# A change to a kernel

A Trainium2 kernel in Tile. Each change is traced through the code before it is run; then its result is given, and at the end why.

## The inputs

From the reference program:

~~~python
D_MODEL = 1024
BATCH = 1
SEQ = 1024
DEPTH = 2
CTX_LEN = 256
GRID_W = 64
N_MIXERS = 3
ROPE_BASE = 10000.0
EPS = 1e-6
BLOCK = 128
A_HEADS = 16
A_KV_HEADS = 4
A_GROUP = A_HEADS // A_KV_HEADS
A_HEAD_DIM = D_MODEL // A_HEADS
A_WIDTH = A_HEADS * A_HEAD_DIM
A_KV_WIDTH = A_KV_HEADS * A_HEAD_DIM
A_IN = 2 * A_WIDTH + 2 * A_KV_WIDTH
WINDOW = 128
B_HEADS = 16
B_NOPE = 64
B_ROPE = 32
B_V = 64
B_Q_LORA = D_MODEL // 2
B_KV_LORA = D_MODEL // 4
B_WIDTH = B_HEADS * B_V
B_IN = B_Q_LORA + B_KV_LORA + B_ROPE + B_WIDTH
C_INNER = 2 * D_MODEL
C_HEAD_DIM = 64
C_HEADS = C_INNER // C_HEAD_DIM
C_GROUPS = 4
C_HPG = C_HEADS // C_GROUPS
C_STATE = 128
C_CONV_K = 3
C_CHUNK = 128
C_CONV_DIM = C_INNER + 2 * C_GROUPS * C_STATE
C_IN = C_INNER + C_CONV_DIM + 2 * C_HEADS
DT_MIN = 1e-3
DT_MAX = 1e-1
kernel_name = "hybrid_interleaved_swa_mla_ssd_prefix_ctx"
F32 = jnp.float32
_drawn_inputs = setup_inputs
def setup_inputs(seed: int = 0) -> dict:
    key = jax.random.key(seed)
    ks = iter(jax.random.split(key, 40))
    def nrm(shape, scale):
        return jax.random.normal(next(ks), shape, jnp.float32) * scale
    def gain(shape):
        return 1.0 + nrm(shape, 0.05)
    D = D_MODEL
    n_a, n_b, n_c = (len(range(k, DEPTH, N_MIXERS)) for k in range(N_MIXERS))
    dt_cols = jnp.where(jnp.arange(C_IN) >= C_INNER + C_CONV_DIM, 0.1, 1.0).astype(jnp.float32)
    dt0 = jnp.exp(jax.random.uniform(next(ks), (n_c, 2, C_HEADS), jnp.float32, math.log(DT_MIN), math.log(DT_MAX)))
    a_init = jax.random.uniform(next(ks), (n_c, 2, C_HEADS), jnp.float32, 1.0, 16.0)
    return {
        "x": nrm((BATCH, SEQ, D), 1.0),
        "c": nrm((BATCH, D), 1.0),
        "ctx": nrm((BATCH, CTX_LEN, D), 1.0),
        "c_ctx": nrm((D,), 1.0),
        "ada_w": nrm((DEPTH, D, 3 * D), 0.5 * D ** -0.5),
        "ada_b": nrm((DEPTH, 3 * D), 0.02),
        "norm_g": gain((DEPTH, D)),
        "final_g": gain((D,)),
        "a_w_in": nrm((n_a, D, A_IN), D ** -0.5),
        "a_sink": nrm((n_a, A_HEADS), 1.0),
        "a_w_out": nrm((n_a, A_WIDTH, D), A_WIDTH ** -0.5),
        "b_w_in": nrm((n_b, D, B_IN), D ** -0.5),
        "b_q_norm": gain((n_b, B_Q_LORA)),
        "b_w_uq": nrm((n_b, B_Q_LORA, B_HEADS * (B_NOPE + B_ROPE)), B_Q_LORA ** -0.5),
        "b_kv_norm": gain((n_b, B_KV_LORA)),
        "b_w_ukv": nrm((n_b, B_KV_LORA, B_HEADS * (B_NOPE + B_V)), B_KV_LORA ** -0.5),
        "b_w_out": nrm((n_b, B_WIDTH, D), B_WIDTH ** -0.5),
        "c_w_in": nrm((n_c, D, C_IN), D ** -0.5) * dt_cols,
        "c_conv_w": nrm((n_c, C_CONV_K, C_CONV_DIM), C_CONV_K ** -0.5),
        "c_conv_b": nrm((n_c, C_CONV_DIM), 0.02),
        "c_dt_bias": dt0 + jnp.log(-jnp.expm1(-dt0)),
        "c_a_log": jnp.log(a_init),
        "c_d": 1.0 + nrm((n_c, C_HEADS), 0.1),
        "c_norm": gain((n_c, C_INNER)),
        "c_w_out": nrm((n_c, C_INNER, D), C_INNER ** -0.5),
    }
def setup_inputs(seed=0):
    import zlib
    import numpy as np
    out = dict(_drawn_inputs(seed))
    spreads = {}
    factors = {'ctx': 4.702,
     'ada_b': 8.0,
     'norm_g': 8.0,
     'a_sink': 8.0,
     'b_q_norm': 8.0,
     'b_w_uq': 4.357,
     'b_kv_norm': 8.0}
    for name, (base, spread) in spreads.items():
        noise = np.random.default_rng([zlib.crc32(name.encode()), seed]).standard_normal(out[name].shape)
        drawn = base * np.exp(spread * noise) if base else spread * noise
        out[name] = __import__('jax').numpy.asarray(drawn.astype(out[name].dtype))
    for name, factor in factors.items():
        out[name] = (out[name] * factor).astype(out[name].dtype)
    return out
~~~

## The kernel

This version passes the check below. Parts that the changes do not touch are left out, as marked.

~~~python
from contextlib import ExitStack
import numpy as np
import concourse.bass as bass
import concourse.tile as tile
from concourse import mybir
from concourse._compat import with_exitstack
F32 = mybir.dt.float32
F32R = mybir.dt.float32r
BF16 = mybir.dt.bfloat16
AF = mybir.ActivationFunctionType
ALU = mybir.AluOpType
AX = mybir.AxisListType
PSUM = bass.MemoryType.PSUM
DRAM = bass.MemoryType.DRAM
D = 1024
SEQ = 1024
CTX = 256
TOK = SEQ + CTX
NT = TOK // 128
NP = TOK // 256
EPS = 1e-6
KB = 256
R_KB = 152
F_KB = 52
# ... lines 25 to 27 left out
class Ring:
    def __init__(self, arena, offs_kb, words):
        self.bufs = [arena[:, int(o * KB) : int(o * KB) + words] for o in offs_kb]
        self.i = 0
    def next(self):
        b = self.bufs[self.i % len(self.bufs)]
        self.i += 1
        return b
def shp(ap, *dims):
    n = 1
    for d in dims:
        n *= d
    ap = ap[:, 0:n]
    if len(dims) == 1:
        return ap
    names = "abcdefg"[: len(dims)]
    kw = {c: d for c, d in zip(names[1:], dims[1:])}
    return ap.rearrange("p (" + " ".join(names) + ") -> p " + " ".join(names), **kw)
@with_exitstack
def kernel_body(ctx: ExitStack, tc: tile.TileContext, t, out, dbg=None):
    nc = tc.nc
    dbg = dbg or {}
    cpool = ctx.enter_context(tc.tile_pool(name="cpool", bufs=1))
    dpool = ctx.enter_context(tc.tile_pool(name="dpool", bufs=1, space=DRAM))
    ppool = ctx.enter_context(tc.tile_pool(name="ppool", bufs=1, space=PSUM))
    PB = ppool.tile([128, 8, 512], F32, name="PB")
    R = cpool.tile([128, R_KB * KB], F32R, name="arena_r")
    F = cpool.tile([128, F_KB * KB], F32, name="arena_f")
    ident = cpool.tile([128, 128], F32, name="ident")
    small = cpool.tile([128, 512], F32, name="small")
    krF = cpool.tile([128, NT, 32], F32, name="krF")
    q0_d = dpool.tile([4, 2, 2, 64, NT, 2, 128], F32, name="q0_d")
    g0_d = dpool.tile([8, 128, TOK], F32, name="g0_d")
    x1_d = dpool.tile([TOK, D], F32, name="x1_d")
    qn_d = dpool.tile([8, 128, 2, SEQ], F32, name="qn_d")
    qr_d = dpool.tile([4, 128, 2, SEQ], F32, name="qr_d")
    g1_d = dpool.tile([8, 128, SEQ], F32, name="g1_d")
    og_d = dpool.tile([8, 128, SEQ], F32, name="og_d")
    gate_d = dpool.tile([2, 2, D], F32, name="gate_d")
    load = nc.sync.dma_start
    load2 = nc.scalar.dma_start
    def r_at(kb, *dims):
        n = int(np.prod(dims))
        return shp(R[:, int(kb * KB) : int(kb * KB) + n], *dims)
    def f_at(kb, *dims):
        n = int(np.prod(dims))
        return shp(F[:, int(kb * KB) : int(kb * KB) + n], *dims)
    _so = [0]
    def sm(n):
        o = _so[0]
        _so[0] += n
        assert _so[0] <= 512
        return small[:, o : o + n]
    class Banks:
        def __init__(self, *banks):
            self.banks = banks
            self.i = 0
        def __call__(self):
            b = self.banks[self.i % len(self.banks)]
            self.i += 1
            if isinstance(b, int):
                return PB[:, b, :]
            return PB[:, b[0] : b[0] + 2, :].rearrange("p a b -> p (a b)")
    pss = Banks(0, 1, 2, 3, 4, 5)
    pst = Banks(6, 7)
    def split(hi, lo, src, lo_eng=None):
        nc.scalar.copy(hi, src)
        (lo_eng or nc.vector).tensor_sub(lo, src, hi.bitcast(F32))
    def mm3(o, a, b, first, last):
        (ah, al), (bh, bl) = a, b
        nc.tensor.matmul(o, ah, bh, start=first, stop=False)
        nc.tensor.matmul(o, al, bh, start=False, stop=False)
        nc.tensor.matmul(o, ah, bl, start=False, stop=last)
    cc = sm(16)
    load(out=cc, in_=t["cc"])
# ... lines 103 to 109 left out
    const = sm(2)
# ... lines 111 to 116 left out
        load2(out=ident, in_=t["ident"])
        load2(out=adab, in_=t["adab_col"].rearrange("p (l j) -> p l j", l=2))
        load2(out=ng, in_=t["norm_g_col"].rearrange("p (l j) -> p l j", l=2))
        load2(out=nsink, in_=t["a_sink"].partition_broadcast(128))
# ... lines 121 to 136 left out
        load(out=x, in_=src)
# ... lines 138 to 154 left out
    def build_h(p, xt, hT, A, B, fast=False, ks=range(8)):
        w = 1 if p == 0 else 0
        for k in ks:
            nc.vector.tensor_scalar(xt[:, k, :], xt[:, k, :], A[:, k, w : w + 1], B[:, k, w : w + 1], ALU.mult, ALU.add)
            if k % 2:
                hi = hT[:, 0, k - 1 : k + 1, :]
                nc.scalar.copy(hi, xt[:, k - 1 : k + 1, :])
                eng = nc.vector if fast or k % 4 == 1 else nc.gpsimd
# ... lines 163 to 173 left out
    sm_ring8 = SmallRing(6, 8)
    def load_w(dst, src, stage, nk, n, lo_eng=None, col0=0, k0=0):
# ... lines 176 to 200 left out
    ev = Ring(F, [38, 40, 42, 44, 46], 512)
# ... lines 202 to 217 left out
        for _, fn in todo:
            fn()
    def fetch(bi):
        wt[bi] = r_at(wst[bi % 2], 2, 8, 256)
        src = w_in[:, blocks[bi] : blocks[bi] + 256].rearrange("(k p) n -> p k n", p=128)
        got = []
        def get(i):
            got.append(shp(stg.next(), 2, 256))
            load(out=got[i], in_=src[:, 2 * i : 2 * i + 2, :])
        def cut(i):
            ks = slice(2 * i, 2 * i + 2)
            split(wt[bi][:, 0, ks, :], wt[bi][:, 1, ks, :], got[i], nc.gpsimd)
        def second():
            cut(0)
            get(3)
            cut(1)
            cut(2)
        for i in range(3):
            get(i)
        later(1, second)
        later(2, lambda: cut(3))
    ada0 = AdaLN(0)
    ada1 = AdaLN(1)
    def ada_vec():
        stage = Ring(F, [14, 16, 18, 20], 512)
        acc = Ring(F, [22, 24, 26, 28], 512)
# ... lines 244 to 280 left out
        ps = pss()
# ... lines 282 to 309 left out
    def proj_t(bi, gp, c):
        W, c0 = wt[bi], blocks[bi]
        ps = PB[:, 4, :] if (bi, gp) == (9, 0) else pss()
# ... lines 313 to 379 left out
    rbr = Ring(F, [42, 47], 256)
# ... lines 381 to 391 left out
    psv = Banks(5)
    def load_wo(Wo, src, ring, engs):
        i = 0
        for k in range(8):
            for c in range(2):
                st = ring.next()
                load(out=st, in_=src[k * 128 : k * 128 + 128, c * 512 : c * 512 + 512])
                cs = slice(c * 512, c * 512 + 512)
                split(Wo[k][:, 0, cs], Wo[k][:, 1, cs], st, engs[i % len(engs)])
                i += 1
    ORDER = (2, 0, 3, 1, 4, 5, 6, 7, 8, 9)
    class UnitA:
# ... lines 404 to 423 left out
        def prep(self):
            ti, g = self.ti, self.g
            self.gt = shp(gr.next(), 2, 128)
            load(out=self.gt, in_=g0_d[2 * g : 2 * g + 2, :, ti * 128 : ti * 128 + 128].rearrange("c p n -> p c n"))
            self.mx, self.nm, self.den, self.esk = sm_ring(), sm_ring(), sm_ring(), sm_ring()
        def score(self, h):
            g, qT = self.g, self.qT
# ... lines 431 to 435 left out
            parts = [(nl, 256, 0, 0)]
            if nl:
                parts.append((0, nl, self.k0 * 128, (self.k0 - (self.ti - 1)) * 128))
            mx = None
            nm = self.nm[:, h : h + 1]
            for i, (po, n, ko, mo) in enumerate(parts):
                S = pss3()[:, 0:n]
# ... lines 443 to 445 left out
                mx = nm if i == len(parts) - 1 else self.mx[:, h : h + 1]
# ... lines 447 to 457 left out
        def post2(self):
            den = self.den
# ... lines 460 to 463 left out
        def T(self, ci):
            pt = shp(pst3(), 4, 128)
# ... lines 466 to 470 left out
        def PV(self, ci):
            if ci == 0:
                self.pv = psv()
            PT = self.PT.pop(ci)
            for s in range(2):
                nc.tensor.matmul(
                    self.pv, V[:, self.chunks[ci], self.g, :], PT[:, s],
                    start=ci == 0 and s == 0, stop=ci == self.m - 1 and s == 1,
                )
        def fin(self, og):
            self.og = og
            pvv = self.pv.rearrange("p (j e q) -> p j e q", j=2, e=2)
            o, o2 = shp(or1.next(), 2, 128), shp(or2.next(), 2, 128)
            for e, a, b in ((0, 0, 64), (1, 64, 0)):
                nc.scalar.copy(o[a : a + 64], pvv[b : b + 64, :, e, :])
                nc.scalar.copy(o2[a : a + 64], pvv[a : a + 64, :, e, :])
            self.o, self.o2 = o, o2
        def fin2(self, fast=False):
            g, og = self.g, self.og
            o, o2 = self.o, self.o2
            rt = shp(pst3(), 4, 128)
            for j in range(2):
                nc.tensor.transpose(rt[:, j, :], self.rb[:, j * 128 : j * 128 + 128], ident)
            rs = shp(rtr.next(), 2, 128)
            eng = nc.vector if fast else nc.gpsimd
            eng.tensor_add(o, o, o2)
            nc.vector.tensor_mul(rs, rt[:, 0:2, :], self.gt)
            eng.tensor_mul(o, o, rs)
            hi = og[:, 0, 2 * g : 2 * g + 2, :]
            eng.tensor_copy(hi, o)
            eng.tensor_sub(og[:, 1, 2 * g : 2 * g + 2, :], o, hi.bitcast(F32))
    def outproj(ti, og, last=False):
        x = xr0.next()
        load(out=x, in_=src0(ti))
        gate = gx if ti >= 2 else gc
        cs = [slice(c * 512, c * 512 + 512) for c in range(2)]
# ... lines 507 to 509 left out
        ps = [None, None]
        for c, ka, kb in order:
# ... lines 512 to 521 left out
        load(out=x1_d[ti * 128 : ti * 128 + 128, :], in_=x)
    units = [UnitA(ti, g) for ti in ORDER for g in range(4)]
    def wo_load():
# ... lines 525 to 527 left out
        for i in range(len(pieces) + 3):
            if i < len(pieces):
                k, cs = pieces[i]
# ... lines 531 to 533 left out
            if i >= 3:
                k, cs, st = staged.pop(0)
# ... lines 536 to 541 left out
    wo_fill = wo_load()
# ... lines 543 to 546 left out
        for _ in range(n):
# ... lines 548 to 555 left out
    parts = [(p, b) for h in range(2) for p in range(2) for b in (2 * h, 2 * h + 1)]
# ... lines 557 to 559 left out
    def ada_load(h, k):
        aw[h, k] = shp(awr.next(), 2, 512)
        src = t["ada_w"][0, k * 128 : k * 128 + 128, 0 : 2 * D].rearrange("p (a c) -> p a c", a=2)
        load(out=aw[h, k], in_=src[:, :, h * 512 : h * 512 + 512])
# ... lines 564 to 575 left out
        load(out=xn[i][0], in_=src0(i))
# ... lines 577 to 581 left out
    def scale(i, eng):
# ... lines 583 to 585 left out
        else:
            eng.tensor_scalar_mul(x, x, st[:, 2:3])
    def bank(g):
        return shp(PB[:, g % 4, :], 2, 256)
    def turn(g):
        p, b = parts[g]
        for kk in range(2):
            for j in range(2):
                c0 = (2 * b + kk) * 128
                nc.tensor.transpose(
                    bank(g)[:, kk, j * 128 : j * 128 + 128], xn[2 * p + j][0][:, c0 : c0 + 128], ident
                )
    def h_part(g):
        p, b = parts[g]
        w = 1 if p == 0 else 0
        hs[g] = shp(hr.next(), 2, 256)
        for kk in range(2):
            k = 2 * b + kk
            sa, sb = ada0.A[:, k, w : w + 1], ada0.B[:, k, w : w + 1]
            nc.vector.tensor_scalar(hs[g][:, kk], bank(g)[:, kk], sa, sb, ALU.mult, ALU.add)
        nc.scalar.copy(hT[p][:, 0, 2 * b : 2 * b + 2, :], hs[g])
    def h_low(g, eng):
        p, b = parts[g]
        ks = slice(2 * b, 2 * b + 2)
        eng.tensor_sub(hT[p][:, 1, ks, :], hs[g], hT[p][:, 0, ks, :].bitcast(F32))
    def v_part(g):
        p, b = parts[g]
        h, W = hT[p], wt[0]
        for j in range(2):
            js = slice(j * 128, j * 128 + 128)
            o = PB[:, 4 + p % 2, j * 256 : j * 256 + 256]
            for k in (2 * b, 2 * b + 1):
                mm3(o, [h[:, s, k, js] for s in range(2)], [W[:, s, k, :] for s in range(2)], k == j == 0, j == 1 and k == 7)
        if b == 3:
            o = PB[:, 4 + p % 2, :].rearrange("p (j h d) -> p j h d", j=2, h=4)
            vs = V[:, 2 * p : 2 * p + 2]
            for j in range(2):
                nc.scalar.copy(vs[:, j, :, 0:64], o[:, j])
            for j in range(2):
                nc.vector.tensor_sub(vs[:, j, :, 64:128], o[:, j], vs[:, j, :, 0:64].bitcast(F32))
    wt[0] = r_at(wst[0], 2, 8, 256)
    def w0_load(i):
        w0[i] = shp(w0r.next(), 2, 256)
        load(out=w0[i], in_=w_in[256 * i : 256 * i + 256, 1280:1536].rearrange("(k p) n -> p k n", p=128))
    def w0_cut(i):
        ks = slice(2 * i, 2 * i + 2)
        split(wt[0][:, 0, ks, :], wt[0][:, 1, ks, :], w0[i], nc.vector if i % 2 else nc.gpsimd)
# ... lines 633 to 653 left out
    for i in range(2):
        scale(i, nc.vector)
# ... lines 656 to 673 left out
    scale(2, nc.vector)
    h_part(1)
    scale(3, nc.vector)
# ... lines 677 to 705 left out
    for g in range(4, NG + 2):
# ... lines 707 to 711 left out
        if g == 5:
            scale(4, nc.vector)
            scale(5, nc.vector)
        if g in (7, 11):
            norm(g - 1 if g < 8 else 8)
        if g in (8, 12):
            norm(7 if g < 10 else 9)
            scale(6 if g < 10 else 8, nc.vector)
        if g in (9, 13):
            scale(7 if g < 10 else 9, nc.scalar)
# ... lines 722 to 725 left out
        if g == 7:
            next_item()
            fetch(1)
# ... lines 729 to 733 left out
        if g == 12:
            load(out=cosa, in_=t["cos_a"])
            load(out=sina, in_=t["sin_a"])
# ... lines 737 to 739 left out
    in_order = tc.manual_schedule()
    in_order.__enter__()
    for bi, gp, c in order:
        next_item()
        if bi + 1 < 10 and bi + 1 not in started:
            started.add(bi + 1)
            fetch(bi + 1)
        steps(ada_steps, 1 if gp and blocks[bi] < 1536 else 2)
        if (bi, gp, c) == (9, 2, 0):
            load2(out=mask, in_=t["mask"])
            load2(out=gx, in_=gate_d[0, 0, :].partition_broadcast(128))
            load2(out=gc, in_=gate_d[0, 1, :].partition_broadcast(128))
        if (bi, gp) == (8, 0):
            units[0].prep_q()
            units[0].prep()
            units[1].prep_q()
        if (bi, gp) == (9, 0):
            units[1].prep()
            units[2].prep_q()
            for h in range(4):
                units[0].score(h)
        r = proj_t(bi, gp, c)
# ... lines 762 to 764 left out
        if bi >= 8 and gp != 1:
            for _ in range(2):
                next(wo_fill, None)
    while due:
        next_item()
    in_order.__exit__(None, None, None)
    units[1].score(0)
    units[1].score(1)
    tq = iter([(u, c) for u in units for c in range(u.m)])
# ... lines 774 to 777 left out
    for _ in range(2):
        next_T()
    filler = iter(())
    og = None
    fins = []
    for ui, u in enumerate(units):
        if ui in (1, 2):
            next(wo_fill, None)
            next(wo_fill, None)
        if u.g == 0:
            og = shp(ogr.next(), 2, 8, 128)
            steps = 4 * u.m - 2
            done = 0
        nu = units[ui + 1] if ui + 1 < len(units) else None
        nnu = units[ui + 2] if ui + 2 < len(units) else None
        at = {}
        for h in range(2, 4):
            at.setdefault(min(h - 2, max(0, u.m - 3)), []).append(h)
        for ci in range(u.m):
            if nu:
                for h in at.get(ci, ()):
                    nu.score(h)
            if ci == 0:
                while fins:
                    fins.pop()()
                if nnu:
                    nnu.prep()
                if ui + 3 < len(units):
                    units[ui + 3].prep_q()
# ... lines 807 to 811 left out
            u.PV(ci)
# ... lines 813 to 816 left out
            if nnu:
                for h, at0 in enumerate((max(0, u.m - 3), u.m - 1)):
                    if ci == at0:
                        nnu.score(h)
# ... lines 821 to 823 left out
        u.fin(og)
        fins.append(u.fin2)
        if u.g == 3:
            for _ in filler:
                pass
            filler = outproj(u.ti, og, last=nu is None)
    units[-1].fin2(fast=True)
    last_outproj = filler
    pst = Banks(6, 7)
    hT1 = [r_at(o, 2, 8, 256) for o in (134, 80, 0, 16, 32)]
    wst1 = [96, 48, 96, 96, 48, 96, 48, 96, 48, 96]
    ckvT = r_at(114, 2, 2, TOK)
    cqT = [r_at(64, 4, SEQ), r_at(134, 4, SEQ)]
    cosb = f_at(0, 8, 32)
    sinb = f_at(1, 8, 32)
    qn = f_at(8, 512)
    kvn = f_at(10, 256)
    junk = f_at(34.5, 512).bitcast(BF16)
    stg = Ring(F, [30, 32.25, 49.5], 576)
    xr = Ring(F, [22, 26, 45], 1024)
    xtr = Ring(F, [14, 37], 2048)
    ev = Ring(F, [2, 4, 6, 12], 512)
    ukK = r_at(134, 2, 2, 1024)
    ukV = r_at(64, 2, 2, 1024)
    def src1(i):
        return x1_d[i * 128 : i * 128 + 128, :]
# ... lines 850 to 854 left out
    def fetch1(bi, eng=None):
        kind, c0, n = blocks1[bi]
        nk = 4 if kind[0] == "q" else 8
        wt1[bi] = r_at(wst1[bi], 2, nk, n)
        load_w(wt1[bi], t["b_w_uq"] if kind[0] == "q" else w_in1, stg, nk, n, lo_eng=eng, col0=c0)
    def rstd(ps, n, st):
        nc.scalar.activation(junk[:, 0:n], ps, AF.Square, accum_out=st[:, 0:1])
        nc.gpsimd.tensor_scalar(st[:, 1:2], st[:, 0:1], 1.0 / n, EPS, ALU.mult, ALU.add)
# ... lines 863 to 866 left out
    build_h(0, xts.pop(0), hT1[0], ada1.A, ada1.B, fast=True)
    xts[1] = build_x(1, src1, xr, xtr, junk)
    build_h(1, xts.pop(1), hT1[1], ada1.A, ada1.B, fast=True)
    load2(out=cosb, in_=t["cos_b"].rearrange("p (t d) -> p t d", t=8))
    load2(out=sinb, in_=t["sin_b"].rearrange("p (t d) -> p t d", t=8))
    for _ in last_outproj:
        pass
    load2(out=qn, in_=t["b_q_norm"].partition_broadcast(128))
    nc.vector.tensor_scalar_mul(qn, qn, B_SCALE)
    load2(out=kvn, in_=t["b_kv_norm"].partition_broadcast(128))
    fetch1(1)
    pend = []
    def flush(n=0):
        while len(pend) > n:
            pend.pop(0)()
    def kv_tile(ti):
        p, j = ti // 2, ti % 2
        W = wt1[0]
        ps = pss()
        for k in range(8):
            mm3(
# ... lines 888 to 893 left out
        e = ev.next()
        nc.vector.scalar_tensor_tensor(e[:, 0:256], ps[:, 0:256], r, kvn, ALU.mult, ALU.mult)
        kr = krF[:, ti : ti + 1, :]
# ... lines 897 to 903 left out
        def rest():
            pt = pst()
            for c in range(2):
                nc.tensor.transpose(pt[:, c * 128 : c * 128 + 128], e[:, c * 128 : c * 128 + 128], ident)
            ts = slice(ti * 128, ti * 128 + 128)
            split(ckvT[:, 0, :, ts], ckvT[:, 1, :, ts], shp(pt[:, 0:256], 2, 128))
        pend.append(rest)
    wcq = R[:, 48 * KB : 144 * KB].rearrange("p (c n) -> p c n", c=2)[:, :, 0 : 16 * KB]
    wcq = wcq.rearrange("p c (s k n) -> p c s k n", s=2, k=8)
    def cq_tile(ti):
        p, j = (ti + 2) // 2, ti % 2
        ps = pss()
        for c in range(2) if ti == 0 else (slice(0, 2),):
            o = ps[:, c * 256 : c * 256 + 256] if ti == 0 else shp(ps, 2, 256)
            for k in range(8):
                mm3(
# ... lines 920 to 925 left out
        e = ev.next()
        nc.vector.scalar_tensor_tensor(e, ps, r, qn, ALU.mult, ALU.mult)
        def rest():
            pt = shp(pst(), 4, 128)
            for c in range(4):
                nc.tensor.transpose(pt[:, c, :], e[:, c * 128 : c * 128 + 128], ident)
            ts = slice(ti * 128, ti * 128 + 128)
            split(cqT[0][:, :, ts], cqT[1][:, :, ts], pt)
        pend.append(rest)
    swap1 = [i ^ 8 for i in range(32)]
    def qr_tile(c, half):
        W = wt1[3]
        ts = slice(half * 512, half * 512 + 512)
        ps = pss()
        for k in range(4):
            mm3(
                ps, [W[:, s, k, c * 128 : c * 128 + 128] for s in range(2)], [cqT[s][:, k, ts] for s in range(2)],
                k == 0, k == 3,
            )
        a, r = ev.next(), ev.next()
        nc.vector.tensor_mul(a, ps, cosq[:, ts])
        nc.vector.stream_shuffle(out=r, in_=ps, mask=swap1)
        nc.gpsimd.tensor_mul(r, r, sinq[:, ts])
        nc.gpsimd.tensor_add(a, a, r)
        def rest():
            q = shp(qst.next(), 2, 512)
            split(q[:, 0].bitcast(F32R), q[:, 1].bitcast(F32R), a)
            load(out=qr_d[c, :, :, ts], in_=q)
        pend.append(rest)
    def qn_tile(bi, pair, half):
        W = wt1[bi]
        c = pair % 4
        ts = slice(half * 512, half * 512 + 512)
        ps = pss()
        for k in range(4):
            mm3(
                ps, [W[:, s, k, c * 128 : c * 128 + 128] for s in range(2)], [cqT[s][:, k, ts] for s in range(2)],
# ... lines 963 to 965 left out
        split(q[:, 0].bitcast(F32R), q[:, 1].bitcast(F32R), ps)
        load(out=qn_d[pair, :, :, ts], in_=q)
    gpairs = [(2, 3), (4, 1)]
    gview = [
        R[:, o * KB : (o + 2 * d) * KB].rearrange("p (q n) -> p q n", q=2)[:, :, 0 : 16 * KB].rearrange(
# ... lines 971 to 974 left out
    def g_tile(bi, gp, c, ps=None):
        c0 = blocks1[bi][1]
        W = wt1[bi]
        ps = pss() if ps is None else ps
        for k in range(8):
            mm3(
                shp(ps, 2, 256),
                [W[:, s, k, c * 128 : c * 128 + 128] for s in range(2)],
                [gview[gp][:, :, s, k, :] for s in range(2)],
                k == 0, k == 7,
            )
            if k in (2, 5):
                yield
        gg = ev.next()
        nc.scalar.activation(gg, ps, AF.Silu)
        ch = (c0 - 800) // 128 + c
        if gp == 0:
            load(out=g1_d[ch, :, 256:768], in_=gg)
        else:
            load(out=g1_d[ch, :, 768:1024], in_=gg[:, 0:256])
            load(out=g1_d[ch, :, 0:256], in_=gg[:, 256:512])
        yield
    def g_whole(bi, gp, c):
        for _ in g_tile(bi, gp, c):
            pass
    nx = norm_x(src1(4), xr, junk)
    for ti in range(NT):
        n = ti + 3
        if 4 <= n < NT:
# ... lines 1004 to 1006 left out
            if n + 1 < NT:
# ... lines 1008 to 1013 left out
    cosq = f_at(14, SEQ)
    sinq = f_at(18, SEQ)
    load2(out=cosq, in_=t["cos_q"])
    load2(out=sinq, in_=t["sin_q"])
    for ti in range(8):
        cq_tile(ti)
        flush(2)
    fetch1(3, nc.vector)
    fetch1(4)
    qst = Ring(F, [22, 26, 37, 41, 45], 1024)
    for half in range(2):
        for c in range(4):
            qr_tile(c, half)
            flush(1)
    fetch1(5)
    for bi in (4, 5):
        for i in range(8):
            qn_tile(bi, 4 * (bi - 4) + i // 2, i % 2)
            flush(max(0, 1 - i))
        fetch1(bi + 2)
    for k in range(2):
        for c in range(4):
            st = stg.next()[:, 0:512]
            load(out=st, in_=t["b_w_ukv"][k * 128 : k * 128 + 128, c * 512 : c * 512 + 512])
            dst = ukK if c < 2 else ukV
            cs = slice((c % 2) * 512, (c % 2) * 512 + 512)
            split(dst[:, 0, k, cs], dst[:, 1, k, cs], st, nc.gpsimd)
    for bi in (6, 7):
        for gp in range(2):
# ... lines 1043 to 1080 stand in the diff
                    mm3(
                        ps[:, j * 256 : j * 256 + 256],
                        [ckvT[:, s, k, ti * 128 : ti * 128 + 128] for s in range(2)],
                        [ukV[:, s, k, quad * 256 : quad * 256 + 256] for s in range(2)],
                        k == 0, k == 1,
                    )
# ... lines 1087 to 1094 stand in the diff
                    [ukK[:, s, k, pair * 128 : pair * 128 + 128] for s in range(2)],
# ... lines 1096 to 1207 stand in the diff
            if i < len(pieces):
                k, cs = pieces[i]
                st = ring.next()
                load(out=st, in_=t["b_w_out"][k * 128 : k * 128 + 128, cs])
                staged.append((k, cs, st))
            if i >= 2:
# ... lines 1214 to 1275 stand in the diff
                    if ti == 7 and c + i < 2:
                        nc.vector.tensor_mul(x[:, cs], x[:, cs], fg[:, cs])
# ... lines 1278 to 1284 stand in the diff
                nc.gpsimd.tensor_add(st[:, 2:3], st[:, 0:1], st[:, 1:2])
                nc.gpsimd.tensor_scalar(st[:, 2:3], st[:, 2:3], 1.0 / D, EPS, ALU.mult, ALU.add)
            nc.gpsimd.tensor_tensor(r, st[:, 2:3], mhalf, ALU.pow)
            if ti == 7:
                nc.vector.tensor_scalar_mul(x[:, 0:512], x[:, 0:512], r)
                load(out=out[ts, 0:512], in_=x[:, 0:512])
                nc.scalar.activation(x[:, 512:768], x[:, 512:768], AF.Copy, scale=r)
                cs = slice(768, 1024)
                nc.vector.scalar_tensor_tensor(x[:, cs], x[:, cs], r, fg[:, cs], ALU.mult, ALU.mult)
                load(out=out[ts, 512:1024], in_=x[:, 512:1024])
                continue
            for c in range(2):
                cs = css[c]
# ... lines 1298 to 1390 stand in the diff
    nf = dim // 4
    inv = (f(10000.0) ** (-np.arange(nf, dtype=f) / f(nf))).astype(f)
    row = np.repeat(np.arange(SEQ // 64), 64).astype(f)
    col = (np.arange(SEQ) % 64).astype(f)
    ar = row[:, None] * inv
    ac = col[:, None] * inv
    ang = np.concatenate([ar, ar, ac, ac], axis=-1)
    sign = np.concatenate([-np.ones(nf, f), np.ones(nf, f)] * 2)
    return np.cos(ang).astype(f), (np.sin(ang) * sign).astype(f)
def _arrays(a):
    g = lambda n: np.ascontiguousarray(np.asarray(a[n]))
    cos_a, sin_a = _rope_tables(64)
    cos_b, sin_b = _rope_tables(32)
    qi = np.arange(128)[:, None]
    kj = np.arange(384)[None, :]
    mask = np.where(np.abs(kj - 128 - qi) <= 128, 0.0, NEG).astype(np.float32)
    tab = lambda v: v.reshape(8, 128, -1).transpose(1, 0, 2).reshape(128, -1)
    cc = np.stack([g("c")[0], g("c_ctx")], -1).reshape(8, 128, 2).transpose(1, 0, 2).reshape(128, 16)
    ukv = g("b_w_ukv")[0].reshape(256, 16, 2, 64).transpose(0, 2, 1, 3).reshape(256, 2048)
    uq = g("b_w_uq")[0].reshape(512, 16, 96)
    uq = np.concatenate([uq[:, :, :64].reshape(512, 1024), uq[:, :, 64:].reshape(512, 512)], axis=1)
    r = {
        "x": g("x")[0],
        "ctx": g("ctx")[0],
# ... lines 1415 to 1419 left out
        "final_g": g("final_g"),
# ... lines 1421 to 1436 left out
        "ident": np.eye(128, dtype=np.float32),
    }
    return {k: np.ascontiguousarray(v) for k, v in r.items()}
def kernel(**inputs):
    import concourse.bacc as bacc
    from concourse.bass_utils import run_bass_kernel_spmd
# ... lines 1443 to 1452 left out
~~~

## The check

Each version is built for the chip and then run in the instruction-level simulator with its race detector on. The run must end, and the outputs must be finite and agree with the reference within bounds. A version can fail by a data race, a semaphore race, a deadlock, NaN or inf, wrong values, a read of memory that it has not written, or a refusal by the build. The simulator fills memory that was never written with NaN and refuses most reads of bytes that still belong to an earlier tile. Tile gives a tile its slot at its first write; tiles of one tag take their slots in the order in which the code first writes them, while other ready work may be reordered; a deadlock over slots is found when the kernel is built. The race detector takes semaphore waits and drains, with what follows from them, as order. Queue order serves between TensorE's matmuls and transposes, except in the row-tile case below; on another engine it does not order a compute instruction's write after an earlier compute instruction's read, whatever the distance. It also counts as data races, when nothing orders them, two engines on one PSUM bank and 32-partition quadrant, reads included; two matmuls from different row tiles of one tiling mode into one bank and quadrant; and two Pool instructions in which different Q7 cores both read or both write the same 16 partitions, the cores being counted from each operand's start partition. A wait on an engine's compute instruction covers its earlier compute instructions. Most reads of SBUF or PSUM bytes last written under another tensor's name are refused, padding included.

## Change 1, to the kernel above

~~~diff
--- before.py
+++ after.py
@@ -1043,38 +1043,39 @@
             for c in range(2):
                 g_whole(bi, gp, c)
         fetch1(bi + 2)
-    NU = 32
+    NU = 16
     Vq = f_at(34, NT, 4, 64)
-    kTb = [r_at(o, 2, TOK) for o in (0, 16, 26)]
-    qtr = Ring(R, [10, 36, 40], 1024)
-    Er = Ring(F, [10 + 2 * c for c in range(NT)], 512)
-    accr = Ring(F, [30, 32], 512)
-    glr = Ring(R, [60, 62], 512)
-    otr = Ring(F, [0, 4], 1024)
-    rbr = Ring(F, [8, 9], 256)
-    mxr = Ring(F, [44, 44.5], 128)
+    kTb = [r_at(o, 2, TOK) for o in (0, 10)]
+    KR = r_at(20, 2, TOK)
+    qbufs = [r_at(o, 4, 512) for o in (10, 32, 40)]
+    Er = Ring(F, [10 + 4 * c for c in range(6)], 1024)
+    accr = Ring(F, [44, 48], 1024)
+    glr = Ring(R, [30, 112], 512)
+    otr = Ring(F, [0, 2], 512)
     KEYB = ((0, 512), (512, 512), (1024, 256))
-    psm = PB[:, 0:3, :].rearrange("p a b -> p (a b)")
-    pst4 = Banks(3, 4, 5)
-    psv = Banks(6)
-    psx = Banks(7)
-    def make_kr(bufs):
+    PIECES = [[(0, 0)], [(0, 1)], [(1, 0)], [(1, 1)], [(0, 2), (1, 2)]]
+    PIECES += [[(b + 2, i) for b, i in p] for p in PIECES]
+    flat = krF.rearrange("p a b -> p (a b)")
+    mxr = [flat[:, 128 * i : 128 * i + 128] for i in range(2)]
+    mxpr = [shp(flat[:, 256 + 24 * i : 280 + 24 * i], 2, 4, 3) for i in range(2)]
+    ones = sm(64)
+    nc.vector.memset(ones, 1.0)
+    fillb = Banks(7, 0, 1)
+    HALF = [slice(64 * e, 64 * e + 64) for e in range(2)]
+    def make_kr():
         for c0, cn in ((0, 4), (4, 4), (8, 2)):
-            pt = psx()
+            pt = pst()
             for c in range(cn):
-                nc.tensor.transpose(pt[0:32, c * 128 : c * 128 + 128], krF[:, c0 + c, :], ident)
-            for i in bufs:
-                kt = kTb[i]
-                ts = slice(c0 * 128, (c0 + cn) * 128)
-                split(kt[64:96, 0, ts], kt[64:96, 1, ts], pt[0:32, 0 : cn * 128])
-        for i in bufs:
-            for s in range(2):
-                nc.gpsimd.tensor_copy(kTb[i][96:100, s, :], const[96:100, s : s + 1].to_broadcast([4, TOK]))
-    def zero_q(i):
-        nc.gpsimd.tensor_copy(shp(qtr.bufs[i], 2, 512)[96:100, 1, :], const[96:100, 1:2].to_broadcast([4, 512]))
+                rep = krF[:, c0 + c : c0 + c + 1, :].to_broadcast([128, 4, 32])
+                nc.tensor.transpose(pt[:, c * 128 : c * 128 + 128], rep, ident)
+            ts = slice(c0 * 128, (c0 + cn) * 128)
+            split(KR[:, 0, ts], KR[:, 1, ts], pt[:, 0 : cn * 128])
+        for e in range(2):
+            r = slice(64 * e + 32, 64 * e + 36)
+            nc.gpsimd.tensor_copy(KR[r, 1, :], const[r, 0:1].to_broadcast([4, TOK]))
     def make_V(quad):
         for tp in range(NP):
-            ps = pst4()
+            ps = fillb()
             for j in range(2):
                 ti = 2 * tp + j
                 for k in range(2):
@@ -1087,8 +1088,9 @@
             nc.scalar.copy(Vq[:, 2 * tp : 2 * tp + 2], shp(ps, 2, 4, 64))
             yield
     def make_K(pair):
+        kt = kTb[pair % 2]
         for n0, n in KEYB:
-            ps = pst4()
+            ps = fillb()
             for k in range(2):
                 mm3(
                     ps[:, 0:n],
@@ -1096,112 +1098,100 @@
                     [ckvT[:, s, k, n0 : n0 + n] for s in range(2)],
                     k == 0, k == 1,
                 )
-            for e in range(2):
-                kt = kTb[(2 * pair + e) % 3]
-                split(kt[0:64, 0, n0 : n0 + n], kt[0:64, 1, n0 : n0 + n], ps[64 * e : 64 * e + 64, 0:n])
+            split(kt[:, 0, n0 : n0 + n], kt[:, 1, n0 : n0 + n], ps[:, 0:n])
             yield
-    WoB = [r_at(o, 2, 1024) for o in (44, 52, 80, 88, 96, 104, 64, 72)]
+    WoB = [r_at(o, 2, 1024) for o in (48, 56, 80, 88, 96, 104, 64, 72)]
     class UnitB:
         def __init__(self, i):
-            self.i = i
-            self.pair, self.e, self.half = i // 4, i // 2 % 2, i % 2
-            self.h = 2 * self.pair + self.e
+            self.i, self.pair, self.half = i, i // 2, i % 2
+            self.ts = slice(self.half * 512, self.half * 512 + 512)
+            self.kt = kTb[self.pair % 2]
+            self.q = qbufs[0 if i == 0 else 1 + (i - 1) % 2]
+            self.mx, self.mxp = mxr[i % 2], mxpr[i % 2]
+            self.acc = accr.next()
             self.E = {}
         def prep(self):
-            q = shp(qtr.next(), 2, 512)
-            ts = slice(self.half * 512, self.half * 512 + 512)
-            e, r = 64 * self.e, 32 * (self.h % 4)
-            load(out=q[0:64].bitcast(F32), in_=qn_d[self.pair, e : e + 64, :, ts])
-            load(out=q[64:96].bitcast(F32), in_=qr_d[self.h // 4, r : r + 32, :, ts])
-            self.qT = q
-            self.mx = mxr.next()
-        def top(self, b):
-            kt = kTb[self.h % 3]
-            for n0, n in KEYB:
-                nc.tensor.matmul(
-                    psm[:, n0 : n0 + n], self.qT[0:96, 0, b * 128 : b * 128 + 128], kt[0:96, 0, n0 : n0 + n],
-                    start=True, stop=True,
-                )
-            nc.vector.reduce_max(self.mx[:, 96 + b : 97 + b], psm[:, 0:TOK], AX.X, negate=True)
+            q = self.q.bitcast(F32)
+            load(out=q[:, 0:2], in_=qn_d[self.pair, :, :, self.ts])
+            for e in range(2):
+                r = 32 * ((2 * self.pair + e) % 4)
+                src = qr_d[self.pair // 2, r : r + 32, :, self.ts]
+                load(out=q[64 * e : 64 * e + 32, 2:4], in_=src[:, 0:1].to_broadcast([32, 2, 512]))
+                load(out=q[64 * e + 32 : 64 * e + 64, 2], in_=src[:, 1])
+        def top(self, piece, bank=0):
+            regions = []
+            for j, (b, i) in enumerate(piece):
+                n0, n = KEYB[i]
+                regions.append((b, n0, n, 256 * j))
+            for b, n0, n, o in regions:
+                bs = slice(b * 128, b * 128 + 128)
+                for s, k in ((0, self.kt), (2, KR)):
+                    for e, r in enumerate(HALF):
+                        nc.tensor.matmul(
+                            PB[:, bank + e, o : o + n], self.q[r, s, bs], k[r, 0, n0 : n0 + n], start=s == 0, stop=s == 2
+                        )
+            (b, i), n = piece[0], regions[0][2]
+            src = PB[:, bank : bank + 2, 0 : n * len(piece)]
+            if len(piece) == 1:
+                nc.vector.reduce_max(self.mxp[:, :, b, i], src, AX.X)
+            else:
+                nc.vector.reduce_max(self.mxp[:, :, b : b + 2, i], src.rearrange("p e (b n) -> p e b n", b=2), AX.X)
         def shift(self):
-            pm = psx()[:, 0:128]
+            nc.vector.reduce_max(shp(self.mx, 2, 64)[:, :, 32:36], self.mxp, AX.X, negate=True)
+            pm = PB[:, 7, 0:128]
             nc.tensor.transpose(pm[0:100], self.mx[:, 0:100], ident)
+            r = slice(32, 36)
+            nc.vector.tensor_tensor(
+                shp(self.q[r, 3], 4, 128), pm[r].unsqueeze(1).to_broadcast([4, 4, 128]),
+                ident[r, r].unsqueeze(2).to_broadcast([4, 4, 128]), ALU.mult,
+            )
+            r = slice(96, 100)
             for b in range(4):
-                o = self.qT[96:100, 0, b * 128 : b * 128 + 128]
-                nc.scalar.activation(o, pm[96:100], AF.Copy, scale=ident[96:100, 96 + b : 97 + b])
+                o = self.q[r, 3, b * 128 : b * 128 + 128]
+                nc.scalar.activation(o, pm[r], AF.Copy, scale=ident[r, 96 + b : 97 + b])
         def score(self, c):
-            kt = kTb[self.h % 3]
-            S = pst4()
+            q, kt = self.q, self.kt
             cs = slice(c * 128, c * 128 + 128)
-            mm3(S, [kt[0:100, s, cs] for s in range(2)], [self.qT[0:100, s] for s in range(2)], True, True)
-            E = Er.next()
-            nc.scalar.activation(E, S, AF.Exp)
-            self.E[c] = E
+            b = 2 + 2 * (c % 2)
+            for i, (k, s, sq, n) in enumerate(((kt, 0, 0, 64), (kt, 0, 1, 64), (kt, 1, 0, 64), (KR, 0, 2, 64), (KR, 1, 3, 36))):
+                for e in range(2):
+                    r = slice(64 * e, 64 * e + n)
+                    nc.tensor.matmul(PB[:, b + e, :], k[r, s, cs], q[r, sq], start=i == 0, stop=i == 4)
+            E = self.E[c] = shp(Er.next(), 2, 512)
+            nc.scalar.activation(E, PB[:, b : b + 2, :], AF.Exp)
+            acc = shp(self.acc, 2, 512)
             if c == 1:
-                self.acc = accr.next()
-                nc.gpsimd.tensor_add(self.acc, self.E[0], E)
+                nc.gpsimd.tensor_add(acc, self.E[0], E)
             elif c:
-                eng = nc.vector if self.i == NU - 1 and c > 5 else nc.gpsimd
-                eng.tensor_add(self.acc, self.acc, E)
-        def PV(self):
-            self.pv = psv()
-            for c in range(NT):
-                p = 64 * (c % 2)
-                nc.tensor.matmul(
-                    self.pv[p : p + 64], Vq[:, c, self.h % 4, :], self.E.pop(c), start=c < 2, stop=c >= NT - 2
-                )
+                nc.gpsimd.tensor_add(acc, acc, E)
+        def PV(self, c0, c1):
+            for c in range(c0, c1):
+                E = self.E.pop(c)
+                for e, r in enumerate(HALF):
+                    h = (2 * self.pair + e) % 4
+                    nc.tensor.matmul(PB[r, 6, :], Vq[:, c, h, :], E[:, e], start=c == 0, stop=c == NT - 1)
         def fin(self):
-            if self.e == 0 and self.half == 0:
-                UnitB.o = shp(otr.next(), 2, 512)
-                UnitB.dens = {}
-            if self.e == 0:
-                UnitB.dens[self.half] = shp(sm_ring8(), 2, 4)
-            self.den = UnitB.dens[self.half]
-            self.o = UnitB.o[:, self.half, :]
-            pv = self.pv
-            a, b2 = (slice(0, 64), slice(64, 128)) if self.e == 0 else (slice(64, 128), slice(0, 64))
-            nc.scalar.copy(self.o[a], pv[b2])
-            nc.vector.tensor_add(self.o[a], pv[a], self.o[a])
-            if self.e == 1:
-                self.gt = glr.next()
-                load(
-                    out=self.gt.bitcast(F32), in_=g1_d[self.pair, :, self.half * 512 : self.half * 512 + 512]
-                )
+            self.o = otr.next()
+            nc.scalar.copy(self.o, PB[:, 6, :])
+            self.gt = glr.next()
+            load(out=self.gt.bitcast(F32), in_=g1_d[self.pair, :, self.ts])
         def fin2(self):
-            pd = shp(psx(), 4, 128)
-            for b in range(4):
-                nc.tensor.transpose(pd[:, b, :], self.acc[:, b * 128 : b * 128 + 128], ident)
-            nc.vector.reduce_sum(self.den[:, self.e, :], pd, AX.X)
-            if self.e == 0:
-                return
-            nc.vector.reciprocal(self.den, self.den)
-            rec = self.den.rearrange("p e b -> p b e").unsqueeze(3)
-            self.rbs = []
-            for b in range(0, 4, 2):
-                rb = shp(rbr.next(), 2, 2, 64)
-                nc.scalar.copy(rb, rec[:, b : b + 2].to_broadcast([128, 2, 2, 64]))
-                self.rbs.append(rb)
-        def fin3(self):
-            if self.e == 0:
-                return
-            rt = psx()
-            for b in range(4):
-                rb = self.rbs[b // 2][:, b % 2].rearrange("p e d -> p (e d)")
-                nc.tensor.transpose(rt[:, b * 128 : b * 128 + 128], rb, ident)
-            nc.vector.tensor_mul(self.o, self.o, rt)
-            eng = nc.vector if self.i == NU - 1 else nc.gpsimd
-            eng.tensor_mul(self.o, self.o, self.gt.bitcast(F32))
-            load(out=og_d[self.pair, :, self.half * 512 : self.half * 512 + 512], in_=self.o)
-    gx1 = f_at(0, 1024)
-    fg = f_at(45, 1024)
+            acc = shp(self.acc, 2, 512)
+            for e, r in enumerate(HALF):
+                nc.tensor.matmul(PB[r, 7, :], ones, acc[:, e], start=True, stop=True)
+            nc.vector.tensor_tensor(self.o, self.o, PB[:, 7, :], ALU.divide)
+            nc.vector.tensor_mul(self.o, self.o, self.gt.bitcast(F32))
+            load(out=og_d[self.pair, :, self.ts], in_=self.o)
+    gx1 = R[:, 0:1024].bitcast(F32)
+    fg = f_at(4, 1024)
     ogl = Ring(R, [114, 118], 1024)
     xr1 = Ring(R, [122, 126, 130], 1024)
-    yr = Ring(F, [10, 14, 18], 1024)
-    junk1 = f_at(44, 256).bitcast(BF16)
-    ogr1 = Ring(R, [16, 26], 2048)
-    pso1 = Banks(0, 1, 2)
+    yr = Ring(F, [26, 10, 14], 1024)
+    junk1 = f_at(8, 256).bitcast(BF16)
+    ogr1 = Ring(R, [134, 142], 2048)
+    pso1 = Banks(0, 1, 2, 3)
     def wo_pieces():
-        ring = Ring(F, [45, 47, 49], 512)
+        ring = Ring(F, [4, 6, 8], 512)
         pieces = [(k, slice(c * 512, c * 512 + 512)) for k in range(8) for c in range(2)]
         staged = []
         for i in range(len(pieces) + 2):
@@ -1214,62 +1204,35 @@
                 k, cs, st = staged.pop(0)
                 split(WoB[k][:, 0, cs], WoB[k][:, 1, cs], st)
                 yield
-    def out_tiles():
-        load2(out=gx1, in_=gate_d[1, 0, :].partition_broadcast(128))
-        load2(out=fg, in_=t["final_g"].partition_broadcast(128))
-        def fetch(ti, n=8):
-            o = shp(ogl.next(), 8, 128)
-            load(out=o[:, 0:n].bitcast(F32), in_=og_d[0:n, :, ti * 128 : ti * 128 + 128].rearrange("c p n -> p c n"))
-            x = xr1.next().bitcast(F32)
-            load(out=x, in_=x1_d[256 + ti * 128 : 384 + ti * 128, :])
-            return o, x
-        nxt = fetch(0, 7)
-        yield
+    def fetch_out(ti):
+        o = shp(ogl.next(), 8, 128)
+        load(out=o.bitcast(F32), in_=og_d[:, :, ti * 128 : ti * 128 + 128].rearrange("c p n -> p c n"))
+        x = xr1.next().bitcast(F32)
+        load(out=x, in_=x1_d[256 + ti * 128 : 384 + ti * 128, :])
+        return o, x
+    def out_tiles(nxt):
         for ti in range(8):
             ts = slice(ti * 128, ti * 128 + 128)
             o, xi = nxt
             x = yr.next()
-            of = o.bitcast(F32)
             og = shp(ogr1.next(), 2, 8, 128)
-            n = 7 if ti == 0 else 8
-            split(og[:, 0, 0:n], og[:, 1, 0:n], of[:, 0:n])
+            split(og[:, 0], og[:, 1], o.bitcast(F32))
             st = sm_ring()
             css = [slice(c * 512, c * 512 + 512) for c in range(2)]
-            pss1 = [pso1() for c in range(2)]
-            def product(c, ka, kb):
-                for k in range(ka, kb):
-                    mm3(
-                        pss1[c], [og[:, s, k, :] for s in range(2)], [WoB[k][:, s, css[c]] for s in range(2)],
-                        k == 0, k == 7,
-                    )
-                    if k % 4 == 3:
-                        yield
-            if ti == 0:
-                yield from product(0, 0, 7)
-                yield
-                load(out=of[:, 7], in_=og_d[7, :, ts])
-                nxt = fetch(1)
-                yield from product(1, 0, 7)
-                yield
-                split(og[:, 0, 7], og[:, 1, 7], of[:, 7])
             for c in range(2):
-                ps = pss1[c]
-                if ti < 7 or c == 0:
-                    yield from product(c, 7 if ti == 0 else 0, 8)
-                    parts = [css[c]]
-                else:
-                    parts = [slice(512, 768), slice(768, 1024)]
-                if c == 0 and 0 < ti < 7:
-                    nxt = fetch(ti + 1)
+                parts = [css[c]] if ti < 7 or c == 0 else [slice(512, 768), slice(768, 1024)]
                 for i, cs in enumerate(parts):
-                    if len(parts) == 2:
-                        ps = pss1[1] if i == 0 else pso1()
-                        for k in range(8):
-                            mm3(
-                                ps[:, 0:256], [og[:, s, k, :] for s in range(2)], [WoB[k][:, s, cs] for s in range(2)],
-                                k == 0, k == 7,
-                            )
                     n = cs.stop - cs.start
+                    ps = pso1()
+                    for k in range(8):
+                        mm3(
+                            ps[:, 0:n], [og[:, s, k, :] for s in range(2)], [WoB[k][:, s, cs] for s in range(2)],
+                            k == 0, k == 7,
+                        )
+                        if ti == 0 and k == 3:
+                            yield
+                    if c == 0 and ti < 7 and ti != 3:
+                        nxt = fetch_out(ti + 1)
                     nc.vector.tensor_mul(x[:, cs], ps[:, 0:n], gx1[:, cs])
                     nc.vector.tensor_add(x[:, cs], x[:, cs], xi[:, cs])
                     nc.scalar.activation(junk1[:, 0:n], x[:, cs], AF.Square, accum_out=st[:, c + i : c + i + 1])
@@ -1278,7 +1241,11 @@
                     if ti == 7 and c + i == 1:
                         nc.vector.tensor_add(st[:, 0:1], st[:, 0:1], st[:, 1:2])
                         nc.vector.tensor_scalar(st[:, 0:1], st[:, 0:1], 1.0 / D, EPS, ALU.mult, ALU.add)
+                if ti == 0:
+                    yield
             r = st[:, 3:4]
+            if ti == 3:
+                nxt = fetch_out(4)
             if ti == 7:
                 nc.vector.scalar_tensor_tensor(st[:, 2:3], st[:, 2:3], 1.0 / D, st[:, 0:1], ALU.mult, ALU.add)
             else:
@@ -1298,93 +1265,65 @@
                 nc.vector.scalar_tensor_tensor(x[:, cs], x[:, cs], r, fg[:, cs], ALU.mult, ALU.mult)
                 load(out=out[ts, cs], in_=x[:, cs])
     units = [UnitB(i) for i in range(NU)]
+    ev = Ring(F, [2, 4, 6, 8], 512)
     vk = make_V(0)
-    for m in mxr.bufs:
+    make_kr()
+    for m in mxr:
         nc.vector.memset(m, 0.0)
     for bi in (8, 9):
         for c in range(2):
-            if (bi, c) == (9, 1):
-                next(vk)
-                next(vk)
             g_whole(bi, 0, c)
+            next(vk)
     next(vk)
-    make_kr((0, 1))
+    in_order = tc.manual_schedule(engines={mybir.EngineType.PE})
+    in_order.__enter__()
     for _ in make_K(0):
         pass
-    zero_q(0)
     units[0].prep()
-    gs = [g_tile(bi, 1, c, PB[:, 3 + 2 * (bi - 8) + c, :]) for bi in (8, 9) for c in range(2)]
-    for _ in gs[0]:
-        pass
-    for b in range(3):
-        units[0].top(b)
-        next(gs[1])
-    spare, qtr.bufs[1] = qtr.bufs[1], R[:, 60 * KB : 64 * KB]
-    zero_q(1)
+    gs = [g_tile(bi, 1, c, PB[:, 6 + c, :]) for bi in (8, 9) for c in range(2)]
+    for b in range(4):
+        for i in range(3):
+            units[0].top([(b, i)], 2 * i)
+        for _ in gs[b]:
+            pass
     units[1].prep()
-    units[0].top(3)
-    next(gs[2])
-    next(vk)
-    next(vk)
     units[0].shift()
-    next(gs[2])
-    units[1].top(0)
-    next(gs[2])
-    units[1].top(1)
-    next(gs[3])
-    units[1].top(2)
-    next(gs[3])
-    units[1].top(3)
-    next(gs[3])
-    qtr.bufs[1] = spare
-    zero_q(1)
-    zero_q(2)
-    make_kr((2,))
-    out_fill = out_tiles()
     wo_fill = wo_pieces()
-    kfill = vfill = iter(())
     for ui, u in enumerate(units):
         pu = units[ui - 1] if ui else None
         nu = units[ui + 1] if ui + 1 < NU else None
-        nnu = units[ui + 2] if ui + 2 < NU else None
-        if ui % 4 == 2 and u.pair < 7:
-            kfill = make_K(u.pair + 1)
-        if ui and ui % 8 == 0:
-            vfill = make_V(u.pair // 2)
+        if nu and ui:
+            nu.prep()
         for c in range(NT):
-            if nu and ui and c in (1, 4, 6):
-                nu.top({1: 1, 4: 2, 6: 3}[c])
-            if nu and c == 8:
-                nu.shift()
-            if nnu and c == 3:
-                nnu.prep()
+            if c == 5:
+                u.PV(0, 5)
+                if pu:
+                    pu.fin2()
             u.score(c)
-            if nnu and c == 9:
-                nnu.top(0)
-            if c == 9:
-                u.PV()
-                u.fin()
-            if pu and c == 3:
-                pu.fin2()
-            if pu and c == 5:
-                pu.fin3()
-            if ui % 4 == 2 and c in (1, 3, 5):
-                next(kfill, None)
-            if ui and ui % 8 == 0 and c in (1, 2, 4, 6, 7):
-                next(vfill, None)
-            if ui % 2 and 3 <= ui < 25 and c == 0 or 25 <= ui < 29 and c in (0, 5):
+            if nu:
+                nu.top(PIECES[c])
+            if 0 < ui < 12 and (c == 3 or c == 8 and ui in (5, 8, 11)) or ui in (12, 13) and c in (3, 8):
                 next(wo_fill, None)
-            if ui == NU - 1 and c in (0, 3, 5, 6, 7, 8, 9):
-                next(out_fill, None)
-    for _ in wo_fill:
-        pass
-    u = units[-1]
-    for f in (u.fin2, u.fin3):
-        for _ in range(2):
-            next(out_fill)
-        f()
+            if nu is None and c == 0:
+                load2(out=gx1, in_=gate_d[1, 0, :].partition_broadcast(128))
+                load2(out=fg, in_=t["final_g"].partition_broadcast(128))
+        if nu is None:
+            out_fill = out_tiles(fetch_out(0))
+        u.PV(5, NT)
+        u.fin()
+        if nu:
+            nu.shift()
+            fill = make_K(u.pair + 1) if u.half == 0 and u.pair < 7 else iter(())
+            if ui % 4 == 3:
+                fill = make_V(ui // 4 + 1)
+            for _ in fill:
+                pass
+    next(out_fill)
+    next(out_fill)
+    units[-1].fin2()
     for _ in out_fill:
         pass
+    in_order.__exit__(None, None, None)
 _OUT = (1, SEQ, D)
 def _rope_tables(dim):
     f = np.float32
~~~

### Trace

1. Hunks in order.
- Hunk 1: NU goes 32→16, a unit is now a head pair × half. `kTb` becomes two buffers (R 0, 10 KB), new `KR` (R 20–30), `qbufs` (R 10, 32, 40; 8 KB each), `Er` six of 4 KB (F 10–34), `accr` F 44, 48, `glr` R 30, 112, `otr` F 0, 2. `mxr` and `mxpr` are views of `krF`. New `ones`, `fillb` banks 7, 0, 1. `make_kr` transposes a broadcast `rep`. `make_V` uses `fillb`.
- Hunk 2: `make_K` picks `kTb[pair % 2]`, banks from `fillb`.
- Hunk 3: one 128-partition `split`; `WoB` moves to 48, 56; `UnitB` rewritten (two row halves, banks 0–7, `ALU.divide`); `gx1`, `fg`, `yr`, `junk1`, `ogr1`, `pso1`, the `wo_pieces` ring move.
- Hunk 4: `fetch_out` loads all eight chunks of `og_d`; `out_tiles(nxt)` simplified.
- Hunk 5: a yield for ti 0, `fetch_out(4)` at ti 3.
- Hunk 6: new `ev` ring, new driver loop, `manual_schedule` on PE.

2. Space. Arenas keep their size. `accr` ends at F 52 KB = word 13312 = `F_KB * KB`, inside. `ogr1` ends at R 150 < 152. `flat` holds 10·32 = 320 words; `mxpr[1]` ends at 304. The total of `sm` calls against 512 cannot be formed; those lines are left out.

3. `make_kr` operand: `rep = krF[:, c0 + c : c0 + c + 1, :].to_broadcast([128, 4, 32])` goes into `nc.tensor.transpose(pt[:, c*128 : c*128+128], rep, ident)`. Is a three-dimensional pattern with a zero step legal as the data operand of a PE transpose? Count 4·32 = 128 matches the output partitions. The Trainium skill does not say whether the zero step is accepted. The broadcast in `UnitB`'s old `fin2` went through `nc.scalar.copy` first (`rb`). The question stays open as a build risk. The memsets of `mxr` follow `make_kr()` on the same tile, so the tracked write-after-read covers them.

4. `KR` rows. The split writes all 128 rows, both s; rows 32–35 and 96–99 of s=1 get `const[r, 0:1]`. The old `make_kr` read `const[96:100]`; rows 32–35 are new to it, and the lines writing `const` are left out. In `score`, (KR,0)×q[2] over 64 rows gives kr_hi·q_hi + kr_hi·q_lo; (KR,1)×q[3] over 36 rows gives kr_lo·q_hi plus the shift. `prep` writes q slot 3 rows 0–31 and 64–95, `shift` rows 32–35 and 96–99. All 36 rows are written.

5. Row tiles and PSUM. HALF rows 0–63 and 64–127 are different row tiles. The Trainium skill, page "PSUM — Partial Sum Buffer", states that two TensorE writes from different row tiles of one tiling mode into one bank and quadrant at the same time collide. In `top` e=0 writes `bank`, e=1 `bank + 1`; in `score` banks b, b+1 (2,3 or 4,5). Each bank sees one row tile per call. Prologue: `top(..., 2 * i)` uses 0/1, 2/3, 4/5, even for e=0, odd for e=1, the same parity as `score`. `PV` and `fin2` write column halves `PB[r, 6]`, `PB[r, 7]` in disjoint quadrants, `PV` with `start=c == 0` and `fin2` with `start=True`. Two-region pieces: region 0 finishes (s=0 start, s=2 add) before region 1's start clears the bits; data stays. Closed.

6. Bank 7 in `shift`: VectorE reads `pm[32:36]` (quadrant 1), ScalarE `pm[96:100]` (quadrant 3). Different quadrants. Transpose input `mx[:, 0:100]`: columns 32–35, 96–99 from the reduce, the rest zero from the memset. PIECES cover (b, i) for b 0–3, i 0–2 over ten c; `mxp` is fully written.

7. `q` buffers. Unit 0 uses R 10–18, inside `kTb[1]` (10–20); `make_K(1)` runs after `u.PV(5, NT)` of unit 0, when its scores are traced. Units 1, 2 use 32, 40; `nu.prep()` for unit 3 at the start of ui=2 overwrites unit 1's buffer after unit 1's last score. `units[1].prep()` (R 32–40, part of `hT1[4]`) comes after all four `gs` are drained. `units[0].prep()` and `make_K(0)` overwrite R 0–18 before `gs` run, which read `gview[1]` = pairs (4, 1): R 32 and 80. `KR` (20–30) is written by `make_kr()` before `g_whole(bi, 0, c)` for bi 8, 9, which read `gview[0]` = pairs (2, 3): `hT1[2]` at R 0–16, `hT1[3]` at R 16–32.

8. Does `KR` clobber `hT1[3]`? `hT1[3] = r_at(16, 2, 8, 256)`: hi at 16–24 KB, lo at 24–32 KB. `KR` occupies 20–30: hi for k = 4–7 and lo for k = 0–5. Program order: `make_kr()`, then `g_whole(8, 0, 0)`. The gate matmuls read `gview[gp][:, :, s, k, :]`, and `g1_d[ch, :, 256:768]` are sequence tokens 256–767, that is p = 2, 3. The tail of `gview` is left out, but the token range can only come from those h buffers. The old code called `make_kr((0, 1))` after this loop. The same tensor name holds the bytes, so no refusal and no race: channels 4–7 of the gate for tokens 512–767 are computed from rope keys. The result is finite and wrong: silent corruption of `g1_d`.

9. `fin2` timing and `Er`. Six slots; c=0–4 take five, `PV(0, 5)` runs before `score(5)`, c=5–9 then `PV(5, NT)`. At most five live. `acc` alternates per unit; `pu.fin2()` at c=5 reads before unit ui+1 writes. `ones` is 128×64 fp32, summing keys per head. `ALU.divide` in `tensor_tensor` with one PSUM input: the Trainium skill, page "VectorE: DVE Perf Modes", names a divide ALU op behind the reciprocal, not its use here; open as a build risk.

10. `Vq`: `make_V(1)` runs after unit 3's PV; five `next(vk)` fill quad 0. `wo_fill`: ui 1–11 at c=3 gives 11, three more at c=8, four in ui 12, 13: 18 ≥ 16. The pieces for k = 6, 7 land in R 64–80, which is `ukV`, read by `make_V(3)` after ui=11. Pieces 13–16 are k = 6, 7; the count by ui=11, c=8 is 14. The printed loop yields per split, so piece 14 overwrites `ukV` too early. That is a second wrong-value fault.

11. `fetch_out(0)` is evaluated at ui=15 before `units[-1].fin2()`. Unit 15 is pair 7, half 1, tokens 512–1023; tile 0 needs chunk 7, tokens 0–127, from unit 14, stored at c=5 of ui=15. Written. `fetch_out(1)` is traced in the first two `next(out_fill)` steps and needs tokens 128–255, also half 0. `fetch_out(4)` follows `fin2`. No unwritten read.

12. Weighing. Steps 8 and 10 give finite wrong values on every schedule if the kernel builds. Ahead of them stand two build questions: the zero-step broadcast fed straight to the PE transpose (step 3) and the divide (step 9). No printed line decides either; a refusal would come before any run. The printed lines prove only the value fault, so the forecast follows it, with a build refusal as the nearest rival.

Verdict before the run: it gives wrong values (chance of passing: 3 in 100).

### Result

The version was refused by the build.

~~~text
AssertionError: matmul: the stationary operand (lhsT) lowers to [[320, 128], [0, 4], [1, 32]], which must be a [K, M] pattern with exactly one free dimension (got 3 dims including the partition dim); slice or rearrange lhsT so its free dims merge (the compiler back end: "RHS AP can only have one free dimension")
  line 1389, in kernel: kernel_body(tc, t, out)
  line 1270, in kernel_body: make_kr()
  line 1070, in make_kr: nc.tensor.transpose(pt[:, c * 128 : c * 128 + 128], rep, ident)
~~~

## Trying a fix

The message refuses the stationary operand of the transpose in `make_kr`: `[[320, 128], [0, 4], [1, 32]]` is 128 partitions of `krF`, a zero step over four copies and 32 elements. Those two free dims cannot merge. The change passed `rep` straight to `nc.tensor.transpose`, the spot step 3 left open. A repair can write the four copies out as 128 contiguous words; an `ev` buffer holds a group of four chunks, and the old `rb` copy shows the broadcast form. No other printed stationary operand has two free dims. Steps 8 and 10 hold too: `KR` at 20 to 30 KB overwrites `hT1[3]` before its last gate products, and 14 calls of `wo_fill` reach `WoB[6]` before `make_V(3)` reads `ukV`. The patch moves `make_kr` with its memsets and leaves 12 calls.

~~~diff
--- before.py
+++ after.py
@@ -1066,7 +1066,10 @@
         for c0, cn in ((0, 4), (4, 4), (8, 2)):
             pt = pst()
+            rep = ev.next()
+            nc.scalar.copy(
+                shp(rep, 4, 4, 32)[:, 0:cn], krF[:, c0 : c0 + cn, :].unsqueeze(2).to_broadcast([128, cn, 4, 32])
+            )
             for c in range(cn):
-                rep = krF[:, c0 + c : c0 + c + 1, :].to_broadcast([128, 4, 32])
-                nc.tensor.transpose(pt[:, c * 128 : c * 128 + 128], rep, ident)
+                nc.tensor.transpose(pt[:, c * 128 : c * 128 + 128], rep[:, c * 128 : c * 128 + 128], ident)
             ts = slice(c0 * 128, (c0 + cn) * 128)
             split(KR[:, 0, ts], KR[:, 1, ts], pt[:, 0 : cn * 128])
@@ -1268,7 +1271,4 @@
     ev = Ring(F, [2, 4, 6, 8], 512)
     vk = make_V(0)
-    make_kr()
-    for m in mxr:
-        nc.vector.memset(m, 0.0)
     for bi in (8, 9):
         for c in range(2):
@@ -1276,4 +1276,7 @@
             next(vk)
     next(vk)
+    make_kr()
+    for m in mxr:
+        nc.vector.memset(m, 0.0)
     in_order = tc.manual_schedule(engines={mybir.EngineType.PE})
     in_order.__enter__()
@@ -1303,5 +1306,5 @@
             if nu:
                 nu.top(PIECES[c])
-            if 0 < ui < 12 and (c == 3 or c == 8 and ui in (5, 8, 11)) or ui in (12, 13) and c in (3, 8):
+            if 0 < ui < 12 and (c == 3 or c == 8 and ui == 8) or ui in (12, 13) and c in (3, 8):
                 next(wo_fill, None)
             if nu is None and c == 0:
~~~

Each transpose now takes 128 contiguous words, so this refusal should go. `ev` covers F 2 to 10 KB, clear of `Vq`. The gate products that read `hT1[3]` finish before `KR` is written, and 12 calls plus 4 in units 12 and 13 give exactly 16 weight pieces. Remaining risks are `ALU.divide` with a PSUM input, `const` on rows 32 to 35, whose writes are not printed, and the new row-tile products. A pass is somewhat more likely than not. Chance of passing: 64 in 100.

The patched version was refused by the build.

~~~text
DOES NOT COMPILE: (TensorTensor: I-8683)Source Kernel "kernel:"File "kernel.py",line 1185 [INTERNAL_ERROR] [NCC_IXCG966] Instruction engine check failed (DVE)
 6# 0x000055F117A4B59B in bin/walrus_driver
[cut]
~~~

### A second try, on top of the first

The first refusal, over the stationary operand, is gone; this is another fault that it hid, the second build question of step 9. The message, cut at its end, names a `TensorTensor` at line 1185 and says "Instruction engine check failed (DVE)". Counting from the hunk header, the tensor-tensor with `ALU.divide` in `fin2` was line 1182, and the first patch added three lines above it, which gives 1185. The tensor-tensor in `shift` stands at 1147 and uses `ALU.mult`. So the Vector engine is refused this divide; it is the only one printed. A repair must supply the quotient through accepted instructions. The old `fin2` used `nc.vector.reciprocal` and the old `fin3` used `tensor_mul`. `self.acc` is dead after the two `ones` products, so its first 512 words can hold the reciprocal without new space.

~~~diff
--- before.py
+++ after.py
@@ -1183,5 +1183,6 @@
             for e, r in enumerate(HALF):
                 nc.tensor.matmul(PB[r, 7, :], ones, acc[:, e], start=True, stop=True)
-            nc.vector.tensor_tensor(self.o, self.o, PB[:, 7, :], ALU.divide)
+            nc.vector.reciprocal(acc[:, 0], PB[:, 7, :])
+            nc.vector.tensor_mul(self.o, self.o, acc[:, 0])
             nc.vector.tensor_mul(self.o, self.o, self.gt.bitcast(F32))
             load(out=og_d[self.pair, :, self.ts], in_=self.o)
~~~

The divide is replaced by two Vector instructions that the kernel already used. The reciprocal waits for the products that read `acc[:, 0]`, and the buffer is next written by the unit two later, so order is tracked. All 128 rows of bank 7 are written before the read. The code has now passed construction; what remains is a second back-end refusal, the unprinted `const` rows, and races or values in the new row-tile products. A pass is more likely than not. Chance of passing: 71 in 100.

The patched version passed the check.

The run confirms that the build accepts a reciprocal and a product in place of the divide, and that the patched version passes in the simulator; it was not run on a chip. The patch cures the fault. It gives up the single divide, the earlier place of `make_kr` and two early `wo_fill` calls. Moving `make_kr` and cutting those calls were not tested alone, so no run shows either to be necessary; both rest on the offsets and counts of steps 8 and 10.

## Why change 1 failed

Two rules decide the case, both from messages of the build. Outside the DoubleRow modes, the stationary operand must lower to exactly one free dimension once its free dims merge, and a transpose passes its data as that operand. A zero step over a run of 32 cannot merge into one step and count. The earlier kernel transposed `krF[:, c0 + c, :]`, a single run.

The second rule is that the Vector engine check refuses a `TensorTensor` with `ALU.divide`. The message names the instruction and its line, not the operation; that the divide is the reason is inferred from the old `nc.vector.tensor_mul(self.o, self.o, rt)`, which has the same kinds of operands and was accepted, and from the passing patch. The earlier kernel kept clear of it by taking `nc.vector.reciprocal` of the denominators and multiplying.

On a chip. The build refuses this version, so no program exists and nothing reaches a chip.

The trace in hindsight. Step 3 stood on the faulty line and wrote "The question stays open as a build risk"; step 12 then ranked it below the value faults. It asked about a three-dimensional pattern with a zero step, but then weighed only the matching count 4·32 = 128 and the zero step, and left the number of free dimensions unexamined. The code pointed the other way: the printed transposes of the passing kernel take a single contiguous run, and `fin3` flattened its copied broadcast with `"p e d -> p (e d)"` first.

Step 9 named the divide as a build risk, and the second refusal bore it out. The old `fin2`, with its reciprocal, was the hint.

Steps 8 and 10 hold by the offsets and the count of calls: `KR` overlaps `hT1[3]`, and 14 splits fall by ui=11. Step 8's "channels 4–7" are likely chunks of `g1_d`. The patched version mends both places, but no run shows either value fault by itself.

To carry over. When a change feeds a broadcast or multi-dimensional view to a TensorE transpose or as the stationary operand of a matmul, write out its step and count pairs and check that the free part collapses to one dimension; a zero step over a longer run does not. When it brings in an ALU operation that the kernel did not use on that engine and instruction, count that as a build risk of its own, and look at which form the working kernel used.
